# A change to a kernel

A Trainium2 kernel in raw Bass. Each change is traced through the code before it is run; then its result is given, and at the end why.

## The inputs

From the reference program:

~~~python
D_MODEL = 1024
BATCH = 1
SEQ = 128
DEPTH = 2
DEC_BATCH = 1
DEC_SEQ = 256
PAST_LEN = 128
GRID_W = 64
HEAD_DIM = 64
NA_HEADS = 4
NA_WIN_H = 8
NA_WIN_W = 16
MLA_HEADS = 6
MLA_Q_RANK = 256
MLA_KV_RANK = 128
MLA_NOPE_DIM = 64
MLA_ROPE_DIM = 32
MLA_V_DIM = 64
MLA_QK_DIM = MLA_NOPE_DIM + MLA_ROPE_DIM
SWA_HEADS = 6
SWA_KV_HEADS = 2
SWA_WINDOW = 128
ROPE_BASE = 10000.0
Q_BLOCK = 128
N_EXPERTS = 16
N_EXPERT_GROUPS = 4
EXPERTS_PER_GROUP = N_EXPERTS // N_EXPERT_GROUPS
TOP_K = 2
D_EXPERT = 512
RMS_EPS = 1e-6
N_MOD = 6
NA_IN = 3 * NA_HEADS * HEAD_DIM
MLA_IN = MLA_Q_RANK + MLA_KV_RANK + MLA_ROPE_DIM
SWA_IN = (SWA_HEADS + 2 * SWA_KV_HEADS) * HEAD_DIM
IN_WIDTH = NA_IN + MLA_IN + SWA_IN
MIX_WIDTH = NA_HEADS * HEAD_DIM + MLA_HEADS * MLA_V_DIM + SWA_HEADS * HEAD_DIM
kernel_name = "hybrid_prefix_flow_trunk_step"
~~~

The reference program's inputs, by name, type and shape:

~~~text
x_prompt: float32 [1, 128, 1024]
x_sample: float32 [1, 256, 1024]
c: float32 [1, 1024]
cache_na_k: float32 [1, 2, 128, 4, 64]
cache_na_v: float32 [1, 2, 128, 4, 64]
cache_mla_ckv: float32 [1, 2, 128, 128]
cache_mla_kpe: float32 [1, 2, 128, 32]
cache_swa_k: float32 [1, 2, 128, 2, 64]
cache_swa_v: float32 [1, 2, 128, 2, 64]
c_ctx: float32 [1024]
w_ada: float32 [2, 1024, 6144]
b_ada: float32 [2, 6144]
g_attn: float32 [2, 1024]
w_in: float32 [2, 1024, 1824]
g_mla_q: float32 [2, 256]
w_mla_qb: float32 [2, 256, 576]
g_mla_kv: float32 [2, 128]
w_mla_kvb: float32 [2, 128, 768]
na_rpb: float32 [2, 4, 15, 31]
swa_sink: float32 [2, 6]
w_out: float32 [2, 1024, 1024]
g_ffn: float32 [2, 1024]
w_router: float32 [1024, 16]
b_router: float32 [16]
w_gate: float32 [2, 16, 1024, 512]
w_up: float32 [2, 16, 1024, 512]
w_down: float32 [2, 16, 512, 1024]
g_final: float32 [1024]
~~~

## The kernel

This version passes the check below. Parts that the changes do not touch are left out, as marked.

~~~python
from contextlib import ExitStack
import numpy as np
import concourse.bass as bass
from concourse import mybir
F32 = mybir.dt.float32
F32R = mybir.dt.float32r
BF16 = mybir.dt.bfloat16
I32 = mybir.dt.int32
ALU = mybir.AluOpType
ACT = mybir.ActivationFunctionType
AX = mybir.AxisListType
P = 128
D = 1024
KT = D // P
DEPTH = 2
TP = 128
TS = 256
T = TP + TS
NT = T // P
# ... lines 20 to 22 left out
HD = 64
NAH, NWH, NWW = 4, 8, 16
# ... lines 25 to 28 left out
NE, NG, EPG, TOPK = 16, 4, 4, 2
DE = 512
EPS = 1e-6
# ... lines 32 to 45 left out
ADA_FIRST = [(0, c) for c in range(4)]
ADA_ATT = [(0, c) for c in range(4, 10)] + [(1, c) for c in range(4)]
ADA_ROUTE = [[(0, 10), (0, 11), (1, 8), (1, 9)], [(1, 10), (1, 11)]]
ADA_BETWEEN = [(1, c) for c in range(4, 8)]
ADA_ALL = ADA_FIRST + ADA_ATT + ADA_ROUTE[0] + ADA_BETWEEN + ADA_ROUTE[1]
# ... lines 51 to 111 left out
    put("before", np.tile((e[None, :] < e[:, None]).astype(np.float32).reshape(1, 16), (P, 1)))
    put("tokid", i[:, None] + P * np.arange(NT)[None, :] - BIG)
    return c
def ada_jobs(chunks):
    rows, turned = [f"A{x}{c}" for x, c in chunks], [f"B{x}{c}" for x, c in chunks]
    return [rows[0]] + [j for pair in zip(rows[1:] + [None], turned) for j in pair if j]
def ada_in_step(i):
    if i % 2 or i // 2 > len(ADA_ATT):
        return []
    k = i // 2
    return [f"A{x}{c}" for x, c in ADA_ATT[k:k + 1]] + ([f"B{x}{c}" for x, c in ADA_ATT[k - 1:k]] if k else [])
BETWEEN = [f"{kind}{x}{c}" for kind, i in zip("AAABBBAB", (0, 1, 2, 0, 1, 2, 3, 3)) for x, c in [ADA_BETWEEN[i]]]
BETWEEN_LAST, BETWEEN_ROWS, BETWEEN_SUMS, BETWEEN_SPREAD, BETWEEN_FIRST = (BETWEEN[:4], BETWEEN[4:5], BETWEEN[5:6], BETWEEN[6:7],
                                                                          BETWEEN[7:])
# ... lines 126 to 132 stand in the diff
        for i in range(NS + LAG_PV):
            if i < NS:
                n.append(f"S{i}")
            n += ENTRY.get(i, [])
            if l == 0:
                n += ada_in_step(i)
            if 0 <= i - LAG_T < NS:
# ... lines 140 to 146 stand in the diff
        order += rows if l else ([(1, j) for j in BETWEEN_LAST] + rows[:2] + [(1, j) for j in BETWEEN_ROWS] + rows[2:] +
                                 [(1, j) for j in BETWEEN_SUMS])
    order += ["nfb"] + [f"fo{t}{h}" for h in range(2) for t in range(NT)]
    at, signalled, busy, where = 0, [0] * NB, [None] * NB, {}
    for j in order:
        wide = j[1] in PAIRED if type(j) is tuple else False
# ... lines 153 to 156 left out
        before = {busy[k] for k in taken if busy[k] is not None}
# ... lines 158 to 176 left out
def norm_no(l, which):
    return 2 * l + which
def squares_before(l, which):
    return (PIECES + KT) * l + PIECES * which
def roots_before(l, which):
    return 4 * l + 3 * which
def build(nc, A, C_dram, O):
    with ExitStack() as ctx:
        def sb(name, shape, dt=F32):
            return ctx.enter_context(nc.sbuf_tensor(name, shape, dt))
# ... lines 187 to 190 left out
        def sem(name):
            return ctx.enter_context(nc.semaphore(name))
        ring, ring_r = zip(*(both(f"ring{i}", [P, CW]) for i in range(SLOTS)))
        cst = sb("cst", [P, KEPT_W])
        zT = sb("zT", [P, KT, T])
        hT = sb("hT", [P, KT, T])
        vT = sb("vT", [P, 2, P])
        modT = sb("modT", [P, DEPTH, 48, 2])
        gain = sb("gain", [P, 2, KT, 2])
        sil = sb("sil", [P, 3, 16])
        sil32 = sb("sil32", [P, KT, 32])
        arow = sb("arow", [P, 512])
        identb = sb("identb", [P, P], BF16)
        swab = sb("swab", [P, 2 * TS], BF16)
        sinks = sb("sinks", [P, DEPTH, SH])
        ns = sb("ns", [P, 6, NT])
        st = sb("st", [P, 4, 6, 2])
        nsink = sb("nsink", [P, DEPTH, 3, 2])
        wr = sb("wr", [P, KT, NE])
        brt = sb("brt", [P, NE])
        cnt = sb("cnt", [P, 4])
        cnti = sb("cnti", [P, 2], I32)
        idxg = sb("idxg", [P, NE], I32)
# ... lines 214 to 219 stand in the diff
        work, work_r = both("work", [P, WORK])
        at = [0]
        def carve(n, base=None, src=work):
            if base is not None:
                at[0] = base
            a = at[0]
            at[0] += n
            assert at[0] <= WORK, at[0]
            return src[:, a:a + n]
        def c3(v, a):
            return v.rearrange("p (a b) -> p a b", a=a)
        xrows = c3(carve(NT * D, 0), NT)
# ... lines 232 to 257 left out
        cq = c3(carve(2 * T, pr_at), 2)
        ropet = c3(carve(2 * TS), 2)
        ckvT = carve(TK)
        bpad = carve(TW)
        swq_sw, swk_sw = hT[:, 3:6, 0:TS], arow[:, 0:TS]
        rows_o = hT[:, 6:8, :].rearrange("p a b -> p (a b)")[:, 0:4 * P + RD]
        grow = c3(carve(2 * D, 0), 2)
        xs_hi, xs_lo = (c3(carve(D, src=work_r), KT) for _ in range(2))
        ysb = c3(carve(2 * D), 2)
        sa = carve(DE)
        aT_hi, aT_lo = (c3(carve(DE, src=work_r), 4) for _ in range(2))
        yl_at = at[0]
# ... lines 270 to 276 stand in the diff
        cmp2 = carve(192).rearrange("p (g j i) -> p g j i", j=4, i=4)
        assert at[0] <= 6 * D
        hrow = [grow[:, 0, :], grow[:, 1, :], carve(D, 6 * D)]
        rlog = carve(T)
        yl = carve(2 * NT * D, yl_at).rearrange("p (t k d) -> p t k d", t=NT, k=2)
# ... lines 282 to 285 left out
        hscr = nc.dram_tensor("hscr", [T, D], F32, kind="Internal").ap()
        yscr = nc.dram_tensor("yscr", [TOPK * T, D], F32, kind="Internal").ap()
        bscr = nc.dram_tensor("bscr", [DEPTH * NAH * DRS, GW * TW], F32, kind="Internal").ap()
        bmscr = nc.dram_tensor("bmscr", [P, DEPTH, 2 * NAH * TS], F32, kind="Internal").ap()
        every_bank = ctx.enter_context(nc.psum_tensor("bank", [P, 8, 512], F32))
# ... lines 291 to 296 stand in the diff
        s_vec = sem("s_vec")
        s_swaf = sem("s_swaf")
        s_x = [sem(f"s_x{i}") for i in range(3)]
        s_chainv = sem("s_chainv")
# ... lines 301 to 303 left out
        s_sil = sem("s_sil")
        s_mod = sem("s_mod")
# ... lines 306 to 308 left out
        s_root = sem("s_root")
        s_xn = sem("s_xn")
        s_hv = sem("s_hv")
        s_ha = sem("s_ha")
        s_cache = sem("s_cache")
        s_lat = sem("s_lat")
        s_bs = sem("s_bs")
# ... lines 316 to 328 left out
        s_max = sem("s_max")
        s_snk = sem("s_snk")
        s_nrm = sem("s_nrm")
        s_pv = sem("s_pv")
# ... lines 333 to 338 stand in the diff
        s_cnt = sem("s_cnt")
        s_oneh = sem("s_oneh")
        s_slotp = sem("s_slotp")
        s_slot = sem("s_slot")
# ... lines 343 to 364 left out
        s_gf = {(l, p): [sem(f"s_g_{l}{p}{i}") for i in range(2)] for l in range(DEPTH) for p in range(1, PASSES)}
        s_scf = {(l, p): [sem(f"s_sc_{l}{p}{i}") for i in range(2)] for l in range(DEPTH) for p in range(1, PASSES)}
# ... lines 367 to 380 left out
        def fill_begin(j):
            for b, n in JOB[j][2]:
                nc.tensor.wait_ge(s_evac[b], n)
            return bank(j)
        def filled(j, ins):
            ins.then_inc(s_fill[JOB[j][0]], 1)
        def is_filled(eng, j):
            eng.wait_ge(s_fill[JOB[j][0]], JOB[j][1] + 1)
        def take(eng, j):
            is_filled(eng, j)
            return bank(j)
        def evac(j, ins):
            ins.then_inc(s_evac[JOB[j][0]], 1)
        def read_out(eng, j):
            eng.wait_ge(s_evac[JOB[j][0]], JOB[j][1] + 1)
        class Chain:
            def __init__(self, eng, s):
                self.eng, self.s, self.n = eng, s, 0
            def __call__(self, ins):
                self.n += 1
                ins.then_inc(self.s, 1)
# ... lines 402 to 411 left out
        def sel(cond):
            return slice(TP, T) if cond == 0 else slice(0, TP)
# ... lines 414 to 451 left out
        def _(sp):
# ... lines 453 to 566 left out
            sp.wait_ge(s_store, 16 * 6 * DEPTH)
        @block.tensor
        def _(pe):
            mm = nc.tensor.matmul
            turn_ = nc.tensor.transpose
            def turn4(j, src):
                b = fill_begin(j)
                for k in range(4):
                    last = turn_(b[:, k * P:(k + 1) * P], src(k), ident)
                filled(j, last)
            def piece_sums(l, t, h):
                pe.wait_ge(s_sq, squares_before(l, 0) + 2 * t + h + 1)
                for k in range(4 * h, 4 * h + 4):
                    last = mm(bN[:, t:t + 1], hT[:, k, t * P:(t + 1) * P], ones[:, 0:1], start=(k == 0), stop=(k == KT - 1))
                if (t, h) == (NT - 1, 1):
                    last.then_inc(s_sum, 1)
            def sums_of_added(l):
                pe.wait_ge(s_sqadd, (KT - 1) * (l + 1))
# ... lines 585 to 592 stand in the diff
                    for k in range(nk):
                        last = mm(b[:, t:t + 1], sq[:, k, t * P:(t + 1) * P], ones[:, 0:1], start=(k == 0), stop=(k == nk - 1))
                filled(j, last)
            def spread(j, n):
                pe.wait_ge(s_root, n)
                b = fill_begin(j)
                for t in range(NT):
                    last = mm(b[:, t * P:(t + 1) * P], ns[:, 1, t:t + 1].to_broadcast([P, P]), ident, start=True, stop=True)
                filled(j, last)
            pe.wait_ge(s_const, 16)
            pe.wait_ge(s_vec, 16 * 8)
            b = fill_begin("vecA")
            filled("vecA", turn_(b[:, 0:P], vecs[:, 0, :], ident))
            b = fill_begin("vecB")
            filled("vecB", turn_(b[:, 0:30], vecs[0:30, 1, :], ident[0:30, 0:30]))
            for t in range(NT):
                pe.wait_ge(s_x[t], 16)
                for h in range(2):
                    turn4(f"x{t}{h}", lambda k: xrows[:, t, (4 * h + k) * P:(4 * h + k + 1) * P])
# ... lines 612 to 618 stand in the diff
                    if kind == "A":
                        w = arrived(pe, l, ("ada", x, c)).rearrange("p (k n) -> p k n", k=KT)
                        b = fill_begin((l, j))
                        for k in range(KT):
                            last = mm(b[32 * (k % 4):32 * (k % 4) + 32, :], sil32[:, k, :], w[:, k, :], start=(k < 4), stop=(k >= 4),
                                      skip_group_check=True)
                    else:
                        read_out(pe, (l, f"A{x}{c}"))
                        b = fill_begin((l, j))
                        for k in range(4):
# ... lines 629 to 639 stand in the diff
                    b = fill_begin((l, name))
# ... lines 641 to 653 stand in the diff
                for t in range(NT):
                    proj_rows(f"nav{t}", w, 0, NAH * HD, t)
                w = arrived(pe, l, ("in", 2))[:, 0:KT * 416].rearrange("p (k n) -> p k n", k=KT)
                proj("ckv", w, 0, KR)
                proj("kpe", w, KR - ND, QKD)
                proj("swk", w, KR + RD, P)
# ... lines 660 to 664 left out
                proj("naq0", w, 0, P)
# ... lines 666 to 726 left out
                def scores(i):
# ... lines 728 to 745 left out
                    if t > 0 and g == "swa":
                        for s in range(2):
                            last = mm(b[:, s, 0:TS], identb[:], swab[:, (t - 1) * TS:t * TS], start=False, stop=True,
                                      skip_group_check=True)
# ... lines 750 to 758 left out
                def values(i):
# ... lines 760 to 767 left out
                    for k, c in enumerate(chunks):
                        for s, h in enumerate(hs):
                            o = bO[i // 3 % 2][64 * s:64 * s + 64, t * P:(t + 1) * P]
                            v = (vna[:, c, h * HD:(h + 1) * HD] if g == "na" else mv[:, c, h * VD:(h + 1) * VD] if g == "mla"
                                 else swv[:, c, s * HD:(s + 1) * HD])
                            last = mm(o, v, pt[i % 2][:, s, k * P:(k + 1) * P], start=(k == 0), stop=(k == len(chunks) - 1))
                    last.then_inc(s_pv, 1)
                for i in range(NS + LAG_PV):
                    if i < NS:
                        scores(i)
                    entry(i)
                    for j in ada_in_step(i) if l == 0 else []:
                        ada(j)
                    if 0 <= i - LAG_T < NS:
# ... lines 782 to 815 stand in the diff
                pe.wait_ge(s_mask, l + 1)
                m = rw[:, 4, :].rearrange("p (t e) -> p t e", t=NT)
                b = fill_begin((l, "rank"))
                for t in range(NT):
                    for t2 in range(t):
                        mm(b[:, t * NE:(t + 1) * NE], ones, m[:, t2, :], start=(t2 == 0), stop=False)
                    last = mm(b[:, t * NE:(t + 1) * NE], cv("tri"), m[:, t, :], start=(t == 0), stop=True)
                filled((l, "rank"), last)
                for t in range(NT):
                    last = mm(banks[7][:, 0:NE], ones, m[:, t, :], start=(t == 0), stop=(t == NT - 1))
                last.then_inc(s_counted, 1)
                for j in route[5:]:
                    ada(j)
                for bk in range(NB):
                    pe.wait_ge(s_evac[bk], sum(JOB[j][0] == bk for j in LIST[:LIST.index((l, "y00") if l else (1, BETWEEN[0]))]))
# ... lines 831 to 912 left out
                for t in range(NT):
                    pe.wait_ge(s_ysum, l * NT + t + 1)
                    for h in range(2):
                        turn4((l, f"y{t}{h}"), lambda k: yl[:, t, 0, (4 * h + k) * P:(4 * h + k + 1) * P])
# ... lines 917 to 919 left out
                    for j in BETWEEN_ROWS if (l, t) == (0, 0) else []:
                        ada(j, 1)
                for h in range(2):
                    piece_sums(l + 1, NT - 1, h)
                for j in BETWEEN_SUMS if l == 0 else []:
                    ada(j, 1)
            spread("nfb", roots_before(DEPTH, 0) + 1)
            for h in range(2):
                if h == 0:
                    pe.wait_ge(s_hv, 4 * norm_no(DEPTH, 0) + 1)
                else:
                    read_out(pe, "nfb")
                for t in range(NT):
                    turn4(f"fo{t}{h}", lambda k: hT[:, 4 * h + k, t * P:(t + 1) * P])
        @block.scalar
        def _(act):
            A_ = nc.scalar.activation
            act.wait_ge(s_silx, 1)
            A_(sil[:, 1, :], sil[:, 0, :], ACT.Exp, scale=-1.0).then_inc(s_silx, 1)
            def copy(j, dst, n, rows=slice(0, P), scale=1.0):
                b = take(act, j)
                src = b[rows, 0:n]
                if len(dst.shape) == 3:
                    src = src.rearrange("p (a b) -> p a b", a=dst.shape[1])
                evac(j, A_(dst, src, ACT.Copy, scale=scale))
            for t in range(NT):
                copy(f"x{t}1", zT[:, 4:8, t * P:(t + 1) * P], 512)
            def piece_squares(written):
                for t in range(NT):
                    for h in range(2):
                        read_out(act, written(t, h))
                        x = slice(4 * h, 4 * h + 4), slice(t * P, (t + 1) * P)
                        A_(hT[:, x[0], x[1]], zT[:, x[0], x[1]], ACT.Square).then_inc(s_sq, 1)
            def squares_behind_out(l):
                for n in range(KT):
                    read_out(act, (l, f"op{n}"))
# ... lines 956 to 969 stand in the diff
                    if before >= 0:
                        x = ADA_ALL[before]
                        is_filled(act, (ADA_LAYER[x], "B{}{}".format(*x)))
                    copy((l, j), arow[:], 512)
            for l in range(DEPTH):
                route = ada_jobs(ADA_ROUTE[l])
# ... lines 976 to 982 stand in the diff
                    copy((l, f"nav{t}"), vna[:, t, :], NAH * HD)
                copy((l, "kpe"), kpeT[0:QKD, 0:T], T, rows=slice(0, QKD))
                for t in range(NT):
                    copy((l, f"swv{t}"), swv[:, t, :], P)
                for i in range(2):
                    copy((l, f"naq{i}"), qna[:, i, :], T, scale=SCALE)
                for i in range(2):
                    copy((l, f"nak{i}"), kna[:, i, 0:T], T)
                def swapped_halves(dst, src):
                    half = HD // 2
# ... lines 993 to 1024 left out
                def exps(i):
# ... lines 1026 to 1041 left out
                    for s in range(2):
                        ins = A_(pr[(2 * i + s) % 6][:, 0:n], b[:, s], ACT.Exp, bias=st[:, r, 0, s:s + 1],
                                 accum_out=st[:, r, 1, s:s + 1])
                    evac((l, f"S{i}"), ins)
                    if pair >= 5:
                        A_(st[:, r, 3, :], st[:, r, 2, :], ACT.Exp).then_inc(s_snk, 1)
                def turned(i):
# ... lines 1049 to 1051 left out
                    take(act, (l, f"T{i}"))
                    evac((l, f"T{i}"), A_(pt[i % 2][:, :, 0:n], two_banks((l, f"T{i}"), n), ACT.Copy))
                for i in range(NS + LAG_T):
# ... lines 1055 to 1057 left out
                        exps(i)
                    for j in pieces:
                        ada_row(l, j)
                    if i >= LAG_T:
# ... lines 1062 to 1076 stand in the diff
                    read_out(act, (l, f"hr{t}1"))
                    act.dma_start(hscr[t * P:(t + 1) * P, :], hrow[t]).then_inc(s_hscr, 16)
                for j in route[3:]:
                    ada_row(l, j)
                def experts(p):
                    n = PASSES * l + p
                    def upper(e, kind, slot, i=0, use=0):
# ... lines 1084 to 1089 left out
                        A_(w_hi[:, slot % 2, :], ring[slot][:], ACT.Copy).then_inc(s_hi, 1)
                    def tokens_upper(e):
# ... lines 1092 to 1094 left out
                        A_(xs_hi[:, 4:8, :], bX[1][:].rearrange("p (k s) -> p k s", k=4), ACT.Copy).then_inc(s_xh, 1)
                    def silu(e):
                        act.wait_ge(s_gd, n * NE + e + 1)
                        wait(act, s_at, n * NE + e)
                        A_(sa, bG[:], ACT.Silu).then_inc(s_sg, 1)
                    def turned_upper(e):
                        act.wait_ge(s_at, n * NE + e + 1)
                        wait(act, s_y, n * NE + e)
                        A_(aT_hi, bA[:].rearrange("p (k s) -> p k s", k=4), ACT.Copy).then_inc(s_ah, 1)
                    def rows_out(e, par, stored):
# ... lines 1105 to 1107 left out
                        A_(ysb[:, par, 512:1024], bY[1][:], ACT.Copy).then_inc(s_ys, 1)
# ... lines 1109 to 1158 left out
        def _(v):
            tt, ts, stt, tc = (nc.vector.tensor_tensor, nc.vector.tensor_scalar, nc.vector.scalar_tensor_tensor,
# ... lines 1161 to 1175 left out
            tt(sil32[:, :, 0:2].rearrange("p k c -> p c k"), sil[:, 0, :].rearrange("p (c k) -> p c k", c=2),
               sil[:, 1, :].rearrange("p (c k) -> p c k", c=2), ALU.mult).then_inc(s_sil, 1)
# ... lines 1178 to 1182 left out
            def rsqrt(j, nfeat):
                if j in JOB:
                    b = take(v, j)
                else:
                    v.wait_ge(s_sum, norm_no(*j) + 1)
                    b = bN
                x, y, t1, t2, xh = ns[:, 0, :], ns[:, 1, :], ns[:, 2, :], ns[:, 3, :], ns[:, 5, :]
                ins = ts(x, b[:, 0:NT], 1.0 / nfeat, EPS, ALU.mult, ALU.add)
# ... lines 1191 to 1198 left out
                for i in range(3):
                    chain(tt(t1, y, y, ALU.mult))
                    chain(tt(t2, t1, xh, ALU.mult))
                    ins = stt(y, t2, 1.5, y, ALU.add, ALU.mult)
                    if i < 2:
                        chain(ins)
                ins.then_inc(s_root, 1)
            def ada(l, j):
                if j[0] == "B":
                    x, c = int(j[1]), int(j[2:])
                    b = take(v, (l, j))
                    mod = modT[:, x, 4 * c:4 * c + 4, :]
                    partial = b[:].rearrange("p (j g r) -> p j r g", j=4, g=4)[:, :, 0:2, :]
                    evac((l, j), nc.vector.tensor_reduce(mod, partial, AX.X, ALU.add))
                    read_out(v, (l, j))
                    tt(mod, mod, vT[:, 0, x * 48 + 4 * c:x * 48 + 4 * c + 4].unsqueeze(2).to_broadcast([P, 4, 2]), ALU.add)\
                        .then_inc(s_mod, 1)
            def gains(l, which):
# ... lines 1217 to 1231 stand in the diff
                        evac(j, ins)
                        read_out(v, j)
                    elif k % 2 == 0:
                        ins.then_inc(s_xn, 1)
# ... lines 1236 to 1242 stand in the diff
                    ins = stt(hT[:, k, :], zT[:, k, :], vT[:, 1, 16 + k:17 + k], b[:, 0:T], ALU.mult, ALU.mult)
                    if k == KT // 2 - 1:
                        ins.then_inc(s_hv, 1)
                evac(j, ins)
            for l in range(DEPTH):
                route = ada_jobs(ADA_ROUTE[l])
# ... lines 1249 to 1259 stand in the diff
                    evac((l, f"cq{i}"), ins)
                    for j in BETWEEN_FIRST if l and i == 0 else []:
                        ada(l, j)
                read_out(v, (l, "cq1"))
                tt(sqm[:, 0:2, :], cq, cq, ALU.mult).then_inc(s_sqm, 1)
                b = take(v, (l, "ckv"))
                evac((l, "ckv"), tc(ckvT[:, 0:T], b[:, 0:T]))
                read_out(v, (l, "ckv"))
                tt(sqm[:, 2, :], ckvT[:, 0:T], ckvT[:, 0:T], ALU.mult).then_inc(s_sqm, 1)
                b = take(v, (l, "swk"))
                evac((l, "swk"), tc(swk[:, 0:T], b[:, 0:T]))
# ... lines 1271 to 1273 left out
                for i in range(2):
                    ins = stt(cq[:, i, :], cq[:, i, :], vT[:, 1, 24 + 2 * l + i:25 + 2 * l + i], b[:, 0:T], ALU.mult, ALU.mult)
# ... lines 1276 to 1307 left out
                if l == 0:
                    v.wait_ge(s_bs, 16 * 4)
                    for l2 in range(DEPTH):
                        ts(nsink[:, l2].rearrange("p j s -> p s j"), sinks[:, l2].rearrange("p (s j) -> p s j", s=2), -1.0, None, ALU.mult)
                def top(i):
# ... lines 1313 to 1320 left out
                    ins = nc.vector.tensor_reduce(st[:, r, 0, :], b, AX.X, ALU.max, negate=True)
                    if pair >= 5:
                        chain(ins)
                        chain(tt(st[:, r, 0, :], st[:, r, 0, :], nsink[:, l, pair - 5, :], ALU.min))
                        ins = tt(st[:, r, 2, :], st[:, r, 0, :], nsink[:, l, pair - 5, :], ALU.subtract)
                    ins.then_inc(s_max, 1)
                def norm(i):
# ... lines 1328 to 1337 left out
                    for s in range(2):
                        x = pr[(2 * i + s) % 6][:, 0:n]
                        ts(x, x, st[:, r, 4, s:s + 1], None, ALU.mult).then_inc(s_nrm, 1)
                def out(nth):
# ... lines 1342 to 1345 left out
                    tc(hT[:, pair, :], bO[nth % 2][:, 0:T]).then_inc(s_o, 1)
                for i in range(NS + LAG_PV + 1):
# ... lines 1348 to 1351 left out
                    for j in ada_in_step(i) if l == 0 else []:
                        ada(l, j)
                    if i >= LAG_PV + 1 and (i - LAG_PV - 1) % 3 == 2:
                        out((i - LAG_PV - 1) // 3)
                def add_squares(n):
                    v.wait_ge(s_sq, squares_before(l, 1) + n + 1)
# ... lines 1358 to 1363 stand in the diff
                        x = zT[:, n, sel(cond)]
                        ins = stt(x, b[:, sel(cond)], modT[:, l, 16 + n, cond:cond + 1], x, ALU.mult, ALU.add)
                    evac((l, f"op{n}"), ins)
# ... lines 1367 to 1379 stand in the diff
                def te(x):
                    return x.rearrange("p (t e) -> p t e", t=NT)
                def spread4(x, which):
                    y = g4(x)
                    return (y.unsqueeze(2) if which == "i" else y.unsqueeze(3)).to_broadcast([P, y.shape[1], EPG, EPG])
                before = cv("before").rearrange("p (j i) -> p j i", j=EPG)
                def beaten(x, dst, n):
                    c1, c2 = cmp1[:, 0:n], cmp2[:, 0:n]
                    chain(tt(c1, spread4(x, "i"), spread4(x, "j"), ALU.is_equal))
                    chain(tt(c1, c1, before.unsqueeze(1).to_broadcast([P, n, EPG, EPG]), ALU.mult))
# ... lines 1390 to 1400 stand in the diff
                chain(tt(te(R[3]), te(R[2]), brt[:].unsqueeze(1).to_broadcast([P, NT, NE]), ALU.add))
                beaten(R[3], R[5], NT * NG)
                chain(ts(R[5], R[5], TOPK - 0.5, None, ALU.is_lt))
                chain(tt(R[6], R[3], R[5], ALU.mult))
                chain(nc.vector.tensor_reduce(R[7][:, 0:NT * NG], g4(R[6]), AX.X, ALU.add))
                beaten(R[7][:, 0:NT * NG], R[8][:, 0:NT * NG], NT)
                chain(ts(R[8][:, 0:NT * NG], R[8][:, 0:NT * NG], 0.5, None, ALU.is_lt))
                tt(g4(R[4]), g4(R[5]), R[8][:, 0:NT * NG].unsqueeze(2).to_broadcast([P, NT * NG, EPG]), ALU.mult)\
                    .then_inc(s_mask, 1)
                for j in route[3:5]:
                    ada(l, j)
# ... lines 1412 to 1429 left out
                def experts(p):
                    n = PASSES * l + p
                    if p:
                        ts(rank, rank, -float(P), None, ALU.add).then_inc(s_rest, 1)
# ... lines 1434 to 1439 left out
                    def slots(q):
# ... lines 1441 to 1445 left out
                        nc.vector.tensor_reduce(gsl[:, c], sl[:, :, 2:4], AX.X, ALU.add).then_inc(s_slot, 1)
                    for q in range(NG):
                        if q >= 2:
                            slots(q - 2)
                        for t in range(NT):
                            ins = tt(onehot[:, q % 2, t], cv("iota").unsqueeze(1).to_broadcast([P, EPG, P]),
                                     rk[:, t, q * EPG:(q + 1) * EPG].unsqueeze(2).to_broadcast([P, EPG, P]), ALU.is_equal)
                        ins.then_inc(s_oneh, 1)
                    slots(NG - 2)
                    def rest(e, kind, slot):
                        m = chunk_no(l, p, e, kind)
                        v.wait_ge(s_hi, m + 1)
                        tt(ring_r[slot][:], ring[slot][:], w_hi[:, slot % 2, :].bitcast(F32), ALU.subtract).then_inc(s_lo, 1)
                    def tokens_rest(e):
                        v.wait_ge(s_xh, n * NE + e + 1)
                        for h in range(2):
                            ins = tt(xs_lo[:, 4 * h:4 * h + 4, :], bX[h][:].rearrange("p (k s) -> p k s", k=4),
                                     xs_hi[:, 4 * h:4 * h + 4, :].bitcast(F32), ALU.subtract)
                        ins.then_inc(s_xs, 1)
                    def activate(e, par):
# ... lines 1466 to 1469 left out
                        stt(sa, bU[:], gcol[:, par:par + 1], sa, ALU.mult, ALU.mult).then_inc(s_a, 1)
                    def turned_rest(e):
                        v.wait_ge(s_ah, n * NE + e + 1)
                        tt(aT_lo, bA[:].rearrange("p (k s) -> p k s", k=4), aT_hi.bitcast(F32), ALU.subtract).then_inc(s_as, 1)
# ... lines 1474 to 1515 left out
                def add_rows(t):
                    v.wait_ge(s_yl[t], 16 * (l + 1))
                    tt(yl[:, t, 0, :], yl[:, t, 0, :], yl[:, t, 1, :], ALU.add).then_inc(s_ysum, 1)
# ... lines 1519 to 1521 left out
                for t in range(NT):
                    cond = 1 if t == 0 else 0
                    for h in range(2):
# ... lines 1525 to 1529 left out
                        for k in range(4):
                            x = zT[:, 4 * h + k, t * P:(t + 1) * P]
                            ins = stt(x, b[:, k * P:(k + 1) * P], modT[:, l, 40 + 4 * h + k, cond:cond + 1], x, ALU.mult, ALU.add)
# ... lines 1533 to 1540 left out
        def _(g):
# ... lines 1542 to 1545 left out
            for l in range(DEPTH):
                g.dma_start(sinks[:, l, :], A["swa_sink"][l:l + 1, :].to_broadcast([P, SH])).then_inc(s_bs, 16)
            g.dma_start(brt[:], A["b_router"].rearrange("(o e) -> o e", o=1).to_broadcast([P, NE])).then_inc(s_bs, 16)
            g.dma_start(wr[:], A["w_router"].rearrange("(k p) e -> p k e", p=P)).then_inc(s_bs, 16)
            for i in range(DEPTH * NAH):
                g.dma_start(bpad[DRS * i:DRS * (i + 1), GW - NWW:GW + NWW - 1],
                            A["na_rpb"][i // NAH, i % NAH, NWH - GR:NWH + GR - 1, :]).then_inc(s_bp, 16)
            g.wait_ge(s_bp, 16 * DEPTH * NAH)
            def masked_bias(l):
# ... lines 1555 to 1560 left out
                g.wait_ge(s_bmd, 16 * GR * NAH * (l + 1))
# ... lines 1562 to 1567 left out
            for l in range(DEPTH):
# ... lines 1569 to 1585 left out
                read_out(g, (l, "cache2"))
                g.dma_start(bm.rearrange("p h n -> p (h n)"), bmscr[:, l, :]).then_inc(s_bm, 16)
                g.wait_ge(s_kr, l + 1)
                nc.gpsimd.tensor_copy(mk[ND:QKD, :, :], kpeT[ND:QKD, :].unsqueeze(1).to_broadcast([RD, MH, TK])).then_inc(s_kpr, 1)
                read_out(g, (l, "rows2"))
                for name, src in (("new_na_k", rows_o[:, 0:2 * P]), ("new_mla_ckv", rows_o[:, 2 * P:3 * P]),
                                  ("new_swa_k", rows_o[:, 3 * P:4 * P]), ("new_mla_kpe", rows_o[:, 4 * P:4 * P + RD]),
                                  ("new_na_v", vna[:, 0, :]), ("new_swa_v", swv[:, 0, :])):
                    dst = O[name][0, l]
                    if len(dst.shape) == 3:
                        dst = dst.rearrange("t h d -> t (h d)")
# ... lines 1597 to 1604 stand in the diff
                def experts(p):
                    n = PASSES * l + p
                    for e in range(-2, NE + 2):
                        if e + 2 < NE:
# ... lines 1609 to 1651 left out
~~~

## The check

Each version is built for the chip and then run in the instruction-level simulator with its race detector on. The run must end, and the outputs must be finite and agree with the reference within bounds. A version can fail by a data race, a semaphore race, a deadlock, NaN or inf, wrong values, a read of memory that it has not written, or a refusal by the build. The simulator fills memory that was never written with NaN and refuses most reads of bytes that still belong to an earlier tile.

## Change 1, to the kernel above

~~~diff
--- before.py
+++ after.py
@@ -126,7 +126,7 @@
 def job_order():
     order = ["vecA", "vecB"] + [f"x{t}{h}" for t in range(NT) for h in range(2)]
     for l in range(DEPTH):
-        n = (ada_jobs(ADA_FIRST) if l == 0 else []) + ["n1b"] + (BETWEEN_SPREAD if l else [])
+        n = ["n1b"] + (BETWEEN_SPREAD if l else ada_jobs(ADA_FIRST))
         n += ["cq0"] + (BETWEEN_FIRST if l else []) + ["cq1"] + [f"nav{t}" for t in range(NT)] + ["ckv", "kpe", "swk"] + [f"swv{t}" for t in range(NT)]
         n += ["nqc", "naq0", "nkc", "naq1", "nqb", "nak0", "nkb", "nak1", "rkp", "swq0", "cache1", "cache2", "swq1", "swq2"]
         n += ["mq0", "mq1", "mq2", "mq3", "rm0", "mq4", "mq5", "rm1", "mk0", "mk1", "rm2", "mk2", "mk3", "mk4", "mk5"]
@@ -140,7 +140,7 @@
                 n.append(f"T{i - LAG_T}")
         n += [f"op{k}" for k in range(KT)]
         r = ada_jobs(ADA_ROUTE[l])
-        n += r[0:3] + ["n2b", "router", "hr00", "routerT"] + [f"hr{t}{h}" for t in range(NT) for h in range(2)][1:]
+        n += r[0:2] + ["routerT"] + r[2:3] + ["n2b"] + [f"hr{t}{h}" for t in range(NT) for h in range(2)]
         n += r[3:5] + ["rank"] + r[5:]
         order += [(l, j) for j in n]
         rows = [(l, f"y{t}{h}") for t in range(NT) for h in range(2)]
@@ -214,6 +214,7 @@
         idxs = sb("idxs", [P, NE], I32)
         gsl = sb("gsl", [P, NE])
         gcol = sb("gcol", [P, 2])
+        rbias = sb("rbias", [P, 2])
         wqb = sb("wqb", [P, 2, MH * QKD])
         wkvb = sb("wkvb", [P, MH * (ND + VD)])
         WORK = 16384
@@ -270,7 +271,8 @@
         w_hi = c3(carve(2 * CW, src=work_r), 2)
         vals = carve(NT * NE * 4, src=work_r).rearrange("p (t e c) -> p t e c", t=NT, e=NE)
         rank = carve(NT * NE)
-        wr32 = c3(carve(KT * 32), KT)
+        wz = carve(KT * 2 * 32, 2 * D).rearrange("p (k c e) -> p k c e", k=KT, c=2)
+        wb = c3(carve(KT * 32), KT)
         onehot = carve(2 * NT * EPG * P, 2 * D, work_r).rearrange("p (b t e s) -> p b t e s", b=2, t=NT, e=EPG)
         rw = c3(carve(12 * 48), 12)
         cmp1 = carve(192).rearrange("p (g j i) -> p g j i", j=4, i=4)
@@ -291,6 +293,7 @@
         banks = [every_bank[:, b, :] for b in range(8)]
         bO = banks[6:8]
         bN = banks[7]
+        bR = banks[6]
         bX, bG, bU, bA, bY = banks[0:2], banks[2], banks[3], banks[4], banks[5:7]
         bS = (bA, bG, bU, bY[0])
         s_const = sem("s_const")
@@ -333,6 +336,10 @@
         s_o = sem("s_o")
         s_hscr = sem("s_hscr")
         s_wr = sem("s_wr")
+        s_wz = sem("s_wz")
+        s_router = sem("s_router")
+        s_rlog = sem("s_rlog")
+        s_logit = sem("s_logit")
         s_rexp = sem("s_rexp")
         s_mask = sem("s_mask")
         s_counted = sem("s_counted")
@@ -585,8 +592,8 @@
                 for t in range(NT):
                     last = mm(bN[:, t:t + 1], sq_sum[:, t * P:(t + 1) * P], ones[:, 0:1], start=True, stop=True)
                 last.then_inc(s_sum, 1)
-            def h_ready(l, which, k):
-                pe.wait_ge((s_ha, s_hv)[k % 2], 4 * norm_no(l, which) + k // 2 + 1)
+            def h_ready(l, k):
+                pe.wait_ge((s_ha, s_hv)[k % 2], ((4 + KT) * l, 4 * l)[k % 2] + k // 2 + 1)
             def sums(j, sq, nk):
                 b = fill_begin(j)
                 for t in range(NT):
@@ -612,7 +619,6 @@
             for t in range(NT):
                 for h in range(2):
                     piece_sums(0, t, h)
-            pe.wait_ge(s_sil, 1)
             for l in range(DEPTH):
                 def ada(j, l=l):
                     kind, x, c = j[0], int(j[1]), int(j[2:])
@@ -629,11 +635,11 @@
                             last = turn_(b[:, k * P:(k + 1) * P], arow[:, k * P:(k + 1) * P], ident)
                     filled((l, j), last)
                 route = ada_jobs(ADA_ROUTE[l])
-                def proj(name, w, c, m, first_after=None):
+                def proj(name, w, c, m, paced=False):
                     b = fill_begin((l, name))
                     for k in range(KT):
-                        if first_after is not None:
-                            h_ready(l, first_after, k)
+                        if paced:
+                            h_ready(l, k)
                         last = mm(b[0:m, 0:T], w[:, k, c:c + m], hT[:, k, :], start=(k == 0), stop=(k == KT - 1))
                     filled((l, name), last)
                 def proj_rows(name, w, c, m, t):
@@ -641,13 +647,13 @@
                     for k in range(KT):
                         last = mm(b[:, 0:m], hT[:, k, t * P:(t + 1) * P], w[:, k, c:c + m], start=(k == 0), stop=(k == KT - 1))
                     filled((l, name), last)
-                for j in ada_jobs(ADA_FIRST) if l == 0 else []:
-                    ada(j)
                 spread((l, "n1b"), roots_before(l, 0) + 1)
-                for j in BETWEEN_SPREAD if l else []:
+                if l == 0:
+                    pe.wait_ge(s_sil, 1)
+                for j in BETWEEN_SPREAD if l else ada_jobs(ADA_FIRST):
                     ada(j)
                 w = arrived(pe, l, ("in", 1)).rearrange("p (k n) -> p k n", k=KT)
-                proj("cq0", w, NAH * HD, P, first_after=0)
+                proj("cq0", w, NAH * HD, P, paced=True)
                 for j in BETWEEN_FIRST if l else []:
                     ada(j)
                 proj("cq1", w, NAH * HD + P, P)
@@ -782,34 +788,47 @@
                         turn(i - LAG_T)
                     if i >= LAG_PV:
                         values(i - LAG_PV)
+                def router_part(k):
+                    read_out(pe, (l, f"op{k}"))
+                    for cond in range(2):
+                        c = sel(cond)
+                        last = mm(bR[32 * (k % 4):32 * (k % 4) + 32, c], wz[:, k, cond, :], zT[:, k, c], start=(k < 4), stop=(k >= 4),
+                                  skip_group_check=True)
+                    return last
                 pe.wait_ge(s_o, 8 * (l + 1))
                 for n in range(KT):
                     if n % 4 == 0:
                         w = arrived(pe, l, ("out", n // 4)).rearrange("p (k n) -> p k n", k=KT)
                     proj(f"op{n}", w, (n % 4) * P, P)
+                    if n == 0:
+                        if l == 0:
+                            pe.wait_ge(s_bs, 16 * 4)
+                        pe.wait_ge(s_wr, 3 * (l + 1))
+                        for k in range(KT):
+                            last = mm(bN[32 * (k % 4):32 * (k % 4) + 32, 8:10], wb[:, k, :], modT[:, l, 24 + k, :], start=(k < 4),
+                                      stop=(k >= 4), skip_group_check=True)
+                        last.then_inc(s_router, 1)
+                        pe.wait_ge(s_wz, l + 1)
+                    else:
+                        router_part(n - 1)
                 for j in route[0:1]:
                     ada(j)
+                router_part(KT - 1).then_inc(s_router, 1)
+                pe.wait_ge(s_rlog, 2 * l + 1)
                 sums_of_added(l)
-                for j in route[1:3]:
+                for j in route[1:2]:
                     ada(j)
-                spread((l, "n2b"), roots_before(l, 1) + 1)
-                if l == 0:
-                    pe.wait_ge(s_bs, 16 * 4)
-                pe.wait_ge(s_wr, 2 * (l + 1))
-                b = fill_begin((l, "router"))
-                for k in range(KT):
-                    h_ready(l, 1, k)
-                    last = mm(b[32 * (k % 4):32 * (k % 4) + 32, 0:T], wr32[:, k, :], hT[:, k, :], start=(k < 4), stop=(k >= 4),
-                              skip_group_check=True)
-                filled((l, "router"), last)
-                turn4((l, "hr00"), lambda k: hT[:, k, 0:P])
-                read_out(pe, (l, "router"))
+                pe.wait_ge(s_rlog, 2 * (l + 1))
                 b = fill_begin((l, "routerT"))
                 for t in range(NT):
                     last = turn_(b[:, t * P:(t + 1) * P], rlog[:, t * P:(t + 1) * P], ident)
                 filled((l, "routerT"), last)
-                for i in range(1, 2 * NT):
+                for j in route[2:3]:
+                    ada(j)
+                spread((l, "n2b"), roots_before(l, 1) + 1)
+                for i in range(2 * NT):
                     t, h = divmod(i, 2)
+                    pe.wait_ge(s_ha, (4 + KT) * l + 4 + 4 * (h + 1))
                     turn4((l, f"hr{t}{h}"), lambda k: hT[:, 4 * h + k, t * P:(t + 1) * P])
                 for j in route[3:5]:
                     ada(j)
@@ -956,14 +975,23 @@
                     if n >= 3:
                         act.wait_ge(s_sqadd, (KT - 1) * l + n - 2)
                     A_(sq_new[n % 2] if n else sq_sum, zT[:, n, :], ACT.Square).then_inc(s_sq, 1)
-            def modulate(l, which):
+            def modulate_block(l, which, k):
+                for cond in range(2):
+                    x = hT[:, k, sel(cond)]
+                    last = A_(x, x, ACT.Identity, bias=modT[:, l, 24 * which + k, cond:cond + 1],
+                              scale=gain[:, which, k, cond:cond + 1])
+                last.then_inc(s_ha, 1)
+            def modulate_even(l):
                 for k in range(0, KT, 2):
-                    act.wait_ge(s_xn, 4 * norm_no(l, which) + k // 2 + 1)
-                    for cond in range(2):
-                        x = hT[:, k, sel(cond)]
-                        last = A_(x, x, ACT.Identity, bias=modT[:, l, 24 * which + k, cond:cond + 1],
-                                  scale=gain[:, which, k, cond:cond + 1])
-                    last.then_inc(s_ha, 1)
+                    act.wait_ge(s_xn, (4 + KT - 1) * l + k // 2 + 1)
+                    modulate_block(l, 0, k)
+            def modulate_all(l):
+                for k in range(KT):
+                    if k < KT - 1:
+                        act.wait_ge(s_xn, (4 + KT - 1) * l + 4 + k + 1)
+                    else:
+                        read_out(act, (l, "n2b"))
+                    modulate_block(l, 1, k)
             def ada_row(l, j):
                 if j[0] == "A":
                     before = ADA_ALL.index((int(j[1]), int(j[2:]))) - 1
@@ -976,7 +1004,7 @@
                 piece_squares(lambda t, h: f"x{t}{h}" if l == 0 else (l - 1, f"y{t}{h}"))
                 for j in ada_jobs(ADA_FIRST) if l == 0 else []:
                     ada_row(l, j)
-                modulate(l, 0)
+                modulate_even(l)
                 for j in BETWEEN_SPREAD if l else []:
                     ada_row(l, j)
                 for t in range(NT):
@@ -1062,15 +1090,22 @@
                         turned(i - LAG_T)
                     if i < NS and not pieces:
                         exps(i)
+                act.wait_ge(s_router, 2 * l + 1)
+                A_(rbias[:], bN[:, 8:10], ACT.Copy).then_inc(s_rlog, 1)
                 squares_behind_out(l)
-                for j in route[0:3]:
+                for j in route[0:1]:
                     ada_row(l, j)
-                modulate(l, 1)
                 if l + 1 < DEPTH:
                     act.wait_ge(s_bmw, 16 * (l + 2))
-                copy((l, "router"), rlog, T)
-                read_out(act, (l, "routerT"))
+                act.wait_ge(s_router, 2 * l + 2)
+                for cond in range(2):
+                    last = A_(rlog[:, sel(cond)], bR[:, sel(cond)], ACT.Identity, bias=rbias[:, cond:cond + 1])
+                last.then_inc(s_rlog, 1)
+                for j in route[1:3]:
+                    ada_row(l, j)
+                act.wait_ge(s_logit, l + 1)
                 A_(rw[:, 0, :], rw[:, 0, :], ACT.Exp, scale=-1.0).then_inc(s_rexp, 1)
+                modulate_all(l)
                 for t in range(NT):
                     copy((l, f"hr{t}0"), hrow[t][:, 0:512], 512)
                     copy((l, f"hr{t}1"), hrow[t][:, 512:1024], 512)
@@ -1217,15 +1252,27 @@
                 a = 96 + 16 * which + l * KT
                 g = vT[:, 0, a:a + KT].unsqueeze(2).to_broadcast([P, KT, 2])
                 chain(ts(gain[:, which], modT[:, l, 24 * which + 8:24 * which + 16, :], 1.0, None, ALU.add))
-                chain(tt(gain[:, which], gain[:, which], g, ALU.mult))
+                return tt(gain[:, which], gain[:, which], g, ALU.mult)
+            def modulate(l, which, k):
+                for cond in range(2):
+                    x = hT[:, k, sel(cond)]
+                    ins = ts(x, x, gain[:, which, k, cond:cond + 1], modT[:, l, 24 * which + k, cond:cond + 1],
+                             ALU.mult, ALU.add)
+                ins.then_inc(s_hv, 1)
+            def normalise_first(j):
+                b = take(v, j)
+                for k in range(KT):
+                    ins = tt(hT[:, k, :], zT[:, k, :], b[:, 0:T], ALU.mult)
+                evac(j, ins)
+            def normalise_second(j):
+                b = take(v, j)
+                for k in range(KT):
+                    ins = tt(hT[:, k, :], zT[:, k, :], b[:, 0:T], ALU.mult)
+                    if k < KT - 1:
+                        ins.then_inc(s_xn, 1)
+                evac(j, ins)
             def normalise(j, l, which):
                 b = take(v, j)
-                def modulate(k):
-                    for cond in range(2):
-                        x = hT[:, k, sel(cond)]
-                        ins = ts(x, x, gain[:, which, k, cond:cond + 1], modT[:, l, 24 * which + k, cond:cond + 1],
-                                 ALU.mult, ALU.add)
-                    ins.then_inc(s_hv, 1)
                 for k in range(KT):
                     ins = tt(hT[:, k, :], zT[:, k, :], b[:, 0:T], ALU.mult)
                     if k == KT - 1:
@@ -1236,7 +1283,7 @@
                     else:
                         chain(ins)
                     if k % 2:
-                        modulate(k)
+                        modulate(l, which, k)
             def normalise_last(j):
                 b = take(v, j)
                 for k in range(KT):
@@ -1249,11 +1296,20 @@
                 rsqrt((l, 0), D)
                 for j in BETWEEN_SUMS if l else []:
                     ada(l, j)
-                for j in ada_jobs(ADA_FIRST) if l == 0 else []:
-                    ada(l, j)
-                v.wait_ge(s_mod, len(ADA_FIRST if l == 0 else ADA_FIRST + ADA_ATT))
-                gains(l, 0)
-                normalise((l, "n1b"), l, 0)
+                if l == 0:
+                    normalise_first((l, "n1b"))
+                    for j in ada_jobs(ADA_FIRST):
+                        ada(l, j)
+                    v.wait_ge(s_mod, len(ADA_FIRST))
+                    gains(l, 0).then_inc(s_xn, 4)
+                    v.wait_ge(s_xn, 4)
+                    read_out(v, (l, "n1b"))
+                    for k in range(1, KT, 2):
+                        modulate(l, 0, k)
+                else:
+                    v.wait_ge(s_mod, len(ADA_FIRST + ADA_ATT))
+                    chain(gains(l, 0))
+                    normalise((l, "n1b"), l, 0)
                 for i in range(2):
                     b = take(v, (l, f"cq{i}"))
                     ins = tc(cq[:, i, :], b[:, 0:T])
@@ -1358,6 +1414,12 @@
                     if n > 1:
                         v.wait_ge(s_sqadd, (KT - 1) * l + n - 1)
                     tt(sq_sum, sq_sum, sq_new[n % 2], ALU.add).then_inc(s_sqadd, 1)
+                v.wait_ge(s_mod, ADA_ALL.index((0, 9) if l == 0 else (1, 7)) + 1)
+                chain(gains(l, 1))
+                v.wait_ge(s_bs, 16 * 4)
+                for cond in range(2):
+                    ins = tt(wz[:, :, cond, 0:NE], wr[:], gain[:, 1, :, cond].unsqueeze(2).to_broadcast([P, KT, NE]), ALU.mult)
+                ins.then_inc(s_wz, 1)
                 for n in range(KT):
                     b = take(v, (l, f"op{n}"))
                     for cond in range(2):
@@ -1367,13 +1429,8 @@
                     if n > 1:
                         add_squares(n - 1)
                 read_out(v, (l, "op7"))
-                v.wait_ge(s_mod, ADA_ALL.index((0, 9) if l == 0 else (1, 7)) + 1)
-                gains(l, 1)
                 add_squares(KT - 1)
                 rsqrt((l, 1), D)
-                for j in route[0:3]:
-                    ada(l, j)
-                normalise((l, "n2b"), l, 1)
                 R = [rw[:, i, :] for i in range(12)]
                 def g4(x):
                     return x.rearrange("p (g e) -> p g e", e=EPG)
@@ -1390,11 +1447,21 @@
                     chain(tt(c2, spread4(x, "i"), spread4(x, "j"), ALU.is_gt))
                     chain(tt(c1, c1, c2, ALU.add))
                     chain(nc.vector.tensor_reduce(g4(dst), c1, AX.X, ALU.add))
+                for j in route[0:2]:
+                    ada(l, j)
                 b = take(v, (l, "routerT"))
                 if l + 1 < DEPTH:
                     v.wait_ge(s_bmw, 16 * (l + 2))
+                both_parts = rw[:, 10:12, :].rearrange("p a n -> p (a n)").rearrange("p (t r) -> p t r", t=NT)
                 evac((l, "routerT"), nc.vector.tensor_reduce(
-                    te(R[0]), b[:, 0:T].rearrange("p (t g r) -> p t r g", t=NT, g=4)[:, :, 0:NE, :], AX.X, ALU.add))
+                    both_parts, b[:, 0:T].rearrange("p (t g r) -> p t r g", t=NT, g=4), AX.X, ALU.add))
+                read_out(v, (l, "routerT"))
+                v.wait_ge(s_root, roots_before(l, 1) + 1)
+                chain(tt(te(R[0]), both_parts[:, :, 0:NE], ns[:, 1, :].unsqueeze(2).to_broadcast([P, NT, NE]), ALU.mult))
+                tt(te(R[0]), te(R[0]), both_parts[:, :, NE:2 * NE], ALU.add).then_inc(s_logit, 1)
+                for j in route[2:3]:
+                    ada(l, j)
+                normalise_second((l, "n2b"))
                 v.wait_ge(s_rexp, l + 1)
                 chain(ts(R[1], R[0], 1.0, None, ALU.add))
                 chain(nc.vector.reciprocal(R[2], R[1]))
@@ -1597,8 +1664,9 @@
                     g.dma_start(dst, src).then_inc(s_store, 16)
                 g.wait_ge(s_bs, 16 * 4)
                 g.wait_ge(s_o, 8 * (l + 1))
-                nc.gpsimd.memset(wr32[:, :, NE:32], 0.0).then_inc(s_wr, 1)
-                nc.gpsimd.tensor_copy(wr32[:, :, 0:NE], wr[:]).then_inc(s_wr, 1)
+                nc.gpsimd.memset(wz[:, :, :, NE:32], 0.0).then_inc(s_wr, 1)
+                nc.gpsimd.memset(wb[:, :, 0:NE], 0.0).then_inc(s_wr, 1)
+                nc.gpsimd.tensor_copy(wb[:, :, NE:32], wr[:]).then_inc(s_wr, 1)
                 if l + 1 < DEPTH:
                     masked_bias(l + 1)
                 g.wait_ge(s_hscr, 16 * NT * (l + 1))
~~~

### Trace

1. The hunks, in order.
- `job_order`: "n1b" moves before the first ada jobs; "router" goes; "routerT" sits after `r[0:2]`, then `r[2:3]`, "n2b", and all `hr`.
- `rbias` [P,2] is added. `wr32` becomes `wz` (512 words at 2*D) and `wb` (256).
- `bR = banks[6]`. New semaphores: `s_wz`, `s_router`, `s_rlog`, `s_logit`.
- PE: `h_ready` is recounted; `s_sil` wait moves; `proj` gains `paced`; spread and ada swap; `router_part` accumulates in `bR` between the `op` jobs; a bias matmul goes to `bN[:, 8:10]`; the routerT/n2b/hr order changes.
- ACT: `modulate_block`, `modulate_even`, `modulate_all`; rbias and rlog are evacuated by Identity/Copy.
- DVE: `gains` returns its last instruction; `normalise_first`, `normalise_second`; `wz` is built; logits are scaled by the root afterwards.
- Pool: two memsets and one copy, three `s_wr` increments.

2. Space. `wz` starts at 2048 and ends at 2560; `wb` ends at 2816. `onehot` resets the base to 2*D and takes 2*3*4*128 = 3072 words, to 5120, so `rw` and `cmp1` lie above both. `wz` shares words with `xs_hi` and `onehot`, which the expert phase and the slot code use after the router. Pool writes behind `g.wait_ge(s_o, 8 * (l + 1))`; DVE itself issues `s_o`'s increments after PE's values. What other attention buffers lie there is left out.

3. Coverage of `wz` and `wb`. Pool zeroes `wz[..., 16:32]` and DVE writes `0:16`; PE waits `s_wz` l+1 and `s_wr` 3*(l+1). `wb` is zero in 0:16 and `wr` in 16:32. All 32 columns have a writer before the first read. Row 16+e of a group holds the bias part, and `both_parts` separates 0:16 from 16:32. Nothing unwritten is read.

4. Waits around the router. PE: op0, then `s_wr`, the bias matmuls, `s_router` 2l+1, then `s_wz`. DVE raises `s_wz` before it takes op0, needing only `s_mod` and `s_bs`, so no cycle. ACT copies `bN[:, 8:10]` after `s_router` 2l+1 and raises `s_rlog` to 2l+1; PE waits for that before `sums_of_added` writes bank 7, so bank 7 is not shared at once. The second `s_rlog` increment is ACT's after `s_router` 2l+2, and PE waits 2(l+1) before transposing `rlog`. With route = A, A, B, ..., ACT's row for route[1] needs B of the previous chunk filled; PE fills that B after routerT, whose rlog ACT has already written. This closes without a cycle.

5. Is `bR` accumulated correctly? For k=0, quadrant 0, `router_part` issues cond 0 on columns 128:384 with `start=(k < 4)`, hence True, then cond 1 on columns 0:128, again True. The Trainium skill (PSUM) states that a starting matmul clears the written bits of the whole 2 KiB bank over the quadrants it touches. So the second start clears the bits of columns 128:384. At k=4, same quadrant, start is False: cond 0 finds clear bits in 128:384 and overwrites. The k=0 contribution for the 256 sample tokens is lost; likewise k=1, 2, 3. Columns 0:128 add properly. `skip_group_check=True` silences only a check. Finite but wrong logits follow, so routing for those tokens is wrong. That is a certain fault of values, provided the run reaches the comparison.

6. `bN[:, 8:10]`: one matmul per k, start for k<4 in each quadrant, then k+4 accumulates. No second start lies between. Sound.

7. `s_ha`: per layer `modulate_even` gives 4 and `modulate_all` 8, total 12 = 4+KT. `h_ready` even k at l=1: 12+1 for k=0. For `hr`: 12l+4+4(h+1), so 8 for h=0 and 12 for h=1 at l=0. Agrees.

8. `s_xn`: l=0: gains adds 4, then `normalise_second` adds 7, making 11; l=1: `normalise` adds 4 (k=0,2,4,6), then 7. ACT waits `(4 + KT - 1) * l + ...`, base 11. Agrees. The increment of 4 rides on a Vector instruction; the Trainium skill's overview says compute semaphores go by 1, so this is a small doubt about the build, with no printed line that refuses it.

9. The last semaphore, `s_hv`. Before the change each of four norms ran `modulate` for k=1,3,5,7, giving 16, and `normalise_last` gave one at k = KT//2-1, giving 17. After it, the increments are:
- l=0 first norm, `modulate(l, 0, k)` for 1,3,5,7: 4.
- l=0 second norm: `normalise_second` raises `s_xn` and ACT raises `s_ha`; none here.
- l=1 first norm: 4, total 8.
- l=1 second norm: none.
- `normalise_last`: 1, total 9.

`h_ready` follows this: `(..., 4 * l)[k % 2] + k // 2 + 1` asks for 5 at l=1, k=1, which is right.

10. Is every reader of `s_hv` recounted? The final PE code, untouched by any hunk, is `if h == 0: pe.wait_ge(s_hv, 4 * norm_no(DEPTH, 0) + 1)`. `norm_no(2, 0)` is 2*2+0 = 4, so the wait asks for 17. The semaphore ends at 9. Could another increment supply 8 more? In the old code the printed increments already make exactly 17, and every printed wait counts by 4 per norm, so left-out lines do not add any. PE never issues the `fo` transposes; whoever empties `fo` waits for fills that never arrive, and the output store never happens. The run hangs on every schedule.

11. Remaining places. Layer 0 `normalise_first` fills hT, then `gains` carries `s_xn`; ACT reads hT after that increment, and VectorE is a strict FIFO, with B-chunk waits between. DVE's odd `modulate` stands behind `read_out(v, (l, "n1b"))`. `modulate_all` at k=7 waits `read_out(act, (l, "n2b"))`. `normalise_second` writes hT only after PE's n2b spread, which PE issues after all `op` projections have completed in order. `rsqrt` ends on `s_root`, awaited before `ns[:, 1, :]` is read. `bR` on bank 6 is guarded by `pe.wait_ge(s_o, 8 * (l + 1))`. No unordered pair was found here.

12. Weighing. Two certain faults stand: the lost bits in `bR`, which only the comparison of outputs would show, and PE's wait for 17 on a semaphore that reaches 9. The comparison needs a run that ends, and it does not. The forecast is a deadlock at the final transposes; wrong values would be next, and a build refusal over the increment of 4 is a remote alternative.

Verdict before the run: it deadlocks (chance of passing: 2 in 100).

### Result

The version deadlocked.

~~~text
DeadlockException: Deadlock detected!
simulate(): machine quiescent with 11 timeline(s) still parked — deadlock:
  The program has branches, so an instruction said to be still to come may never run.
  Core 0: PE is stuck at I-7154 (EventSemaphore, just before kernel.py:582): s_hv (Sem117) is 9 and must be >= 17. Everything found on this core that adds to it has run; DVE I-11831 (TensorScalarPtr, kernel.py:1290) is the last in program order.
  Core 0: DVE is stuck at I-11837 (TensorCopy, kernel.py:1606): s_fill5 (Sem213) is 31 and must be >= 32. PE I-7174 (Matmult, kernel.py:582) would add 1, but comes 17 instructions after I-7154, where PE is stuck.
  Core 0: PL is stuck at I-12517 (EventSemaphore): barrier_Pool_Activation_PE_DVE_SP_gather (Sem96) is 0 and must be >= 4. SP I-12514 (Drain, just after kernel.py:572) would add 1, but comes 8 instructions after I-662, where SP is stuck; 3 more instructions would add to it.
  Core 0: ACT is stuck at I-9325 (Activation, kernel.py:963): s_fill2 
~~~

## Trying a fix

Step 10 found it: PE is stuck because `s_hv` is 9 and must be >= 17, though the recount gives `4 * DEPTH + 1`. Step 5's fault waits behind it: in `bR`, `cond` 1 restarts the bank's quadrant, so only `cond` 0 may start.

~~~diff
--- before.py
+++ after.py
@@ -793,5 +793,5 @@
                     for cond in range(2):
                         c = sel(cond)
-                        last = mm(bR[32 * (k % 4):32 * (k % 4) + 32, c], wz[:, k, cond, :], zT[:, k, c], start=(k < 4), stop=(k >= 4),
+                        last = mm(bR[32 * (k % 4):32 * (k % 4) + 32, c], wz[:, k, cond, :], zT[:, k, c], start=(k < 4 and cond == 0), stop=(k >= 4),
                                   skip_group_check=True)
                     return last
@@ -946,5 +946,5 @@
             for h in range(2):
                 if h == 0:
-                    pe.wait_ge(s_hv, 4 * norm_no(DEPTH, 0) + 1)
+                    pe.wait_ge(s_hv, 4 * DEPTH + 1)
                 else:
                     read_out(pe, "nfb")
~~~

The ninth increment comes from `normalise_last` after its fourth block, so the wait for 9 covers what `fo` with h == 0 reads. In `bR`, the start of `cond` 0 clears the quadrant's bits; `cond` 1 then overwrites its own columns, and k + 4 adds to both. The risks left are a race around the relocated `wz` and `wb`, whose neighbours in `work` are partly left out, and the precision of the router's sums. Chance of passing: 77 in 100.

The patched version passed the check.

The pass confirms the two lines together: the run ends and the outputs agree, and the feared race around `wz` and `wb` did not show. Neither hunk was run alone, so the need for the `start` hunk rests on the written-bits rule; the patched version was not run on a chip. The patch cures both faults, adds no wait, and gives up no part of the change.

## Why change 1 failed

A wait whose threshold exceeds the sum of all increments is never met; that follows from the code's arithmetic and the message. Before the change, four norms supplied 16 and `normalise_last` the seventeenth, the count that this line asks for. After it only the first norm of each layer raises `s_hv`, by 4, so the sum is 4 + 4 + 1 = 9.

For `bR`, the rule is the PSUM page's: a start clears a whole bank's bits in its quadrants. Before, one matmul over all T columns started each quadrant once. A chip would hang too; not run.

The trace in hindsight. The forecast of a deadlock was right, and steps 9 and 10 decided it.

Step 5's second fault is supported by the code and the PSUM page. The deadlocked run never reached a comparison, so its wrong values were not seen; the patched version, which starts each quadrant once, passes.

The results settle step 8's doubt: the increment of 4 did not stop the build. Step 2 left open what other attention buffers lie at those words; the pass shows no conflict there. For step 11, the check found no race in the patched version.

To carry over. When a change takes increments away from a semaphore, recount every wait on it against all remaining increments, including waits far from the diff. When one matmul is split by columns within a bank and quadrant, and later matmuls must still add to the pieces, check that only the first piece issued there carries the start flag.
